# A change to a kernel

A Trainium2 kernel in raw Bass. Each change is traced through the code before it is run; then its result is given, and at the end why.

## The inputs

From the reference program:

~~~python
D_MODEL = 1024
BATCH = 1
SEQ = 256
DEPTH = 1
DILATED_PATTERNS = ((128, 1), (512, 4), (2048, 16))
N_GROUPS = len(DILATED_PATTERNS)
HEADS_PER_GROUP = 4
N_HEADS_A = N_GROUPS * HEADS_PER_GROUP
HEAD_DIM = 128
QKV_WIDTH = N_HEADS_A * HEAD_DIM
ATTN_OUT = HEADS_PER_GROUP * HEAD_DIM
CONV_DIM = D_MODEL
CONV_WIDTH = 31
D_FF = 2816
FFN_CONV_WIDTH = 3
N_BUCKETS = 32
MAX_DISTANCE = 2048
IN_WIDTH = 3 * QKV_WIDTH + 2 * CONV_DIM + 2 * D_MODEL
RMS_EPS = 1e-6
LN_EPS = 1e-5
NEG_INF = -1e30
CHUNK = 64
Q_BLOCK = 128
D_A = D_MODEL // 2
N_A = 64
H_A = D_A // N_A
LORA_W = max(32, int(round(1.8 * D_A ** 0.5 / 32)) * 32)
LORA_A = max(32, int(round(1.8 * D_A ** 0.5 / 32)) * 32)
LORA_G = max(32, int(round(0.6 * D_A ** 0.8 / 32)) * 32)
LNX_EPS = 64e-5
D_B = D_MODEL // 2
HD_B = 64
H_B = D_B // HD_B
D_FF_2 = ((8 * D_MODEL // 3 + 255) // 256) * 256
SHIFT_COLS = 3 * D_A + LORA_W + LORA_A + LORA_G
FOX_COLS = 3 * D_B + H_B
_drawn_inputs = setup_inputs
def setup_inputs(seed=0):
    out = dict(first_inputs(seed))
    for name, value in second_inputs(seed + 1).items():
        if name != "x":
            out[name + "_2"] = value
    return out
def setup_inputs(seed=0):
    import zlib
    import numpy as np
    out = dict(_drawn_inputs(seed))
    spreads = {}
    factors = {'b_gate': 7.942,
     'conv_ln_b': 3.286,
     'ffn_conv_b': 3.199,
     'ffn1_norm_2': 4.361,
     'mix_norm_2': 3.067,
     'rwkv_w_up_2': 8.0,
     'rwkv_a0_2': 8.0,
     'rwkv_k_k_2': 53.776,
     'rwkv_k_a_2': 6.026,
     'rwkv_lnx_g_2': 33.593,
     'rwkv_lnx_b_2': 64.0,
     'fox_f_bias_2': 2.793,
     'fox_q_norm_2': 8.0,
     'fox_k_norm_2': 8.0,
     'ffn2_norm_2': 4.808}
    for name, (base, spread) in spreads.items():
        noise = np.random.default_rng([zlib.crc32(name.encode()), seed]).standard_normal(out[name].shape)
        drawn = base * np.exp(spread * noise) if base else spread * noise
        out[name] = __import__('jax').numpy.asarray(drawn.astype(out[name].dtype))
    for name, factor in factors.items():
        out[name] = (out[name] * factor).astype(out[name].dtype)
    return out
~~~

## The kernel

This version passes the check below. Parts that the changes do not touch are left out, as marked.

~~~python
import math
from contextlib import ExitStack
import numpy as np
import concourse.bass as bass
from concourse import mybir
F32 = mybir.dt.float32
F32R = mybir.dt.float32r
ALU = mybir.AluOpType
ACT = mybir.ActivationFunctionType
AX = mybir.AxisListType
P = 128
T = 256
TT = T // P
D = 1024
NT = D // P
# ... lines 16 to 27 left out
FPAIRS = FT // 2
# ... lines 29 to 39 left out
RING = 3
# ... lines 41 to 62 left out
    def value(self, name):
        return self.count.get(name, 0)
    def one(self, name):
        self.count[name] = self.count.get(name, 0) + 1
        return 1
def block_pair(nc, inp, out, scratch, shifted):
    ctx = ExitStack()
    with ctx:
        S = Signals(nc, ctx)
        def sb(name, shape, dt=F32):
            return ctx.enter_context(nc.sbuf_tensor(name, shape, dt))
        bank = [ctx.enter_context(nc.psum_tensor(f"bank{b}", [P, 512], F32)) for b in range(8)]
# ... lines 75 to 77 left out
        X_hi, X_lo = sb("X_hi", [P, NT, T], F32R), sb("X_lo", [P, NT, T], F32R)
        Y_hi, Y_lo = sb("Y_hi", [P, NT, T], F32R), sb("Y_lo", [P, NT, T], F32R)
        x = sb("x", [P, NT, T])
        sq = sb("sq", [P, 4, 512])
        ident, ones, head_ones = sb("ident", [P, P]), sb("ones", [P, P]), sb("head_ones", [P, P])
        par = sb("par", [P, 5 * P])
        eps = sb("eps", [P, 4])
        rcol, rstd, diag = sb("rcol", [P, 4]), sb("rstd", [P, T]), sb("diag", [P, TT, P])
        ARENA = 18700
        arena = sb("arena", [P, ARENA])
        def region(at, *shape):
            n = int(np.prod(shape))
            assert at + n <= ARENA
            v = arena[:, at:at + n]
            if len(shape) == 2:
                v = v.rearrange("p (a b) -> p a b", a=shape[0])
            if len(shape) == 3:
                v = v.rearrange("p (a b c) -> p a b c", a=shape[0], b=shape[1])
            return v
        def flat(v):
            return v.rearrange("p a b -> p (a b)")
        def pairs(b):
            return bank[b][:, :].rearrange("p (m t) -> p m t", m=2)
        def over(v, n):
            return v[:, None, :].to_broadcast([P, n, v.shape[1]])
        rows, staged = {}, []
        def stage(name, group, row, ap, lo=0):
            rows[name] = group * P + row
            staged.append((group, row, lo, ap))
        at = 0
# ... lines 108 to 114 left out
        at = 0
# ... lines 116 to 128 left out
        at = 2 * P
        for name in ("ffn_conv_w", "conv_dw_w"):
            v = inp[name].rearrange("a k (r c) -> (a k r) c", c=P)
            first, done = at, 0
            while done < v.shape[0]:
                n = min(P - at % P, v.shape[0] - done)
                stage(name, at // P, at % P, v[done:done + n, :])
                at, done = at + n, done + n
            rows[name] = first
        assert at <= 5 * P
        def col(name, t=0, lo=0, hi=P):
            return par[lo:hi, rows[name] + t:rows[name] + t + 1]
# ... lines 141 to 170 left out
        A_END = len(chunks)
        def feed_forward(gate, val, down):
            b0 = len(chunks)
# ... lines 174 to 198 left out
        ffn_at = {}
# ... lines 200 to 202 left out
        B0 = len(chunks)
# ... lines 204 to 222 left out
        ffn_at[2] = feed_forward(lambda i: gate_source(2, i), lambda i: val_source(2, i),
                                 lambda i: down_source(2, i))
        TOTAL = len(chunks)
        LAYER_ENDS = (A_END, ffn_at[1], B0, ffn_at[2], TOTAL)
# ... lines 227 to 231 left out
        v_t = region(6144, TT, QKV)
        c_pad = region(9216, NT, PAD + T)
        s_t = region(9216, 2, 768)
        pT = region(9216 + 1536, 768)
        conv = region(11520, NT, T)
        gate_a = region(13568, NT, T)
        bias_t = region(15616, GROUPS * HPG, T)
        gate_c = sq[:, :, :].rearrange("p q (m t) -> p (q m) t", m=2)
        mixed_a = region(3072, NT, T)
# ... lines 241 to 243 left out
        x_in = region(0, TT, D)
        par_in = region(2048, 5, P)
        u_t = region(0, 2, 2 * T)
        acc = region(1024, 2, 2, T)
        act_t, f_t = region(2048, 2 * T), region(2560, 2 * T)
# ... lines 249 to 255 stand in the diff
        r_s, k_s, v_s = region(6144, HT, T), region(7168, HT, T), region(8192, HT, T)
        kk, rate = region(9216, HT, T), region(10240, HT, T)
# ... lines 258 to 271 left out
        fv = region(8192, TT, HALF)
# ... lines 273 to 281 left out
        bank_of, reads, times = {}, {}, [0] * 3
# ... lines 283 to 336 left out
        def ar_part(k):
            return ar.rearrange("p (c t) (k s) -> p t c k s", c=NCH, k=2)[:, :, :, k, :]
# ... lines 339 to 350 stand in the diff
            def all_to_tokens(src, b):
                for c in range(NCH):
# ... lines 353 to 357 left out
            def head_sums(src):
                for tt in range(TT):
# ... lines 360 to 364 left out
            def turn_factors(src, b):
                for t in range(HT):
                    for tt in range(TT):
                        mm = pe.transpose(bank[b + t // 2][:, t % 2 * T + tt * P:t % 2 * T + (tt + 1) * P],
                                          src[:, 2 * tt + t // 2, t % 2 * P:(t % 2 + 1) * P], ident[:])
# ... lines 370 to 377 stand in the diff
                mm = pe.matmul(bank[6 + t // 2][:, t % 2 * T:t % 2 * T + T], lora_w[0:32, 0, t * P:(t + 1) * P],
                               lora_act[0:32, 0, :], start=True, stop=True)
# ... lines 380 to 384 left out
            columns(B0 + 2)
            columns(B0 + 3)
            pe.wait_ge(S["kk_squared"], 1)
            pe.wait_ge(S["rstd"], state["rstd"])
# ... lines 389 to 579 left out
        def act_mixer(told, act, a, split, square, root, spread, state):
# ... lines 581 to 594 left out
            for ready, b, dst, gain, name in (("decay_in", 6, dec, "rwkv_w0_2", "decay_read"),
                                              ("rate_in", 4, rate, "rwkv_a0_2", "rate_read")):
                act.wait_ge(S[ready], 1)
                for t in range(HT):
                    done = name or "act_step"
                    a.activation(dst[:, t, :], bank[b + t // 2][:, t % 2 * T:t % 2 * T + T], ACT.Sigmoid,
                                 bias=col(gain, t)).then_inc(S[done], told.one(done))
# ... lines 602 to 606 left out
            a.activation(head_col, bank[3][:, 256:272], ACT.Sqrt, bias=eps[:, 3:4], scale=1.0).then_inc(
# ... lines 608 to 617 left out
            a.activation(z, z, ACT.Ln, bias=ones[32:32 + NH, 0:1], scale=1.0).then_inc(
                S["forget_log"], told.one("forget_log"))
            split(B0 + 7)
            act.wait_ge(S["sums"], 1)
            a.activation(flat(dec_prev), flat(dec_prev), ACT.Exp).then_inc(S["decays"], told.one("decays"))
            a.activation(flat(dec), flat(dec_inv), ACT.Exp).then_inc(S["decays"], told.one("decays"))
            a.activation(flat(dec_inv), flat(dec_inv), ACT.Exp, scale=-1.0).then_inc(S["decays"], told.one("decays"))
# ... lines 625 to 630 left out
            for n in range(1, LEVELS + 1):
# ... lines 632 to 637 left out
                if n >= 4:
                    m = B_FOX + n
                    act.wait_ge(S["chunk_used"], m + 1)
# ... lines 641 to 643 left out
                    v[1].then_inc(S[f"bank{bank_of[m]}_read"], 1)
# ... lines 645 to 653 left out
            for k, (src, e) in enumerate(((fq, 0), (fk, 0), (y_t, 2))):
# ... lines 655 to 657 left out
                if k == 0:
                    for m in range(B_FOX, B_FOX + 4):
                        act.wait_ge(S[f"bank{bank_of[m]}_read"], reads[m])
                a.activation(flat(late_sq), flat(src), ACT.Square).then_inc(S["late_squared"], told.one("late_squared"))
                act.wait_ge(S["head_sums"], k + 2)
                a.activation(head_col, bank[3][:, 256:272], ACT.Sqrt, bias=eps[:, e:e + 1], scale=1.0 / HD).then_inc(
                    S["head_root"], told.one("head_root"))
                split(B_GA + k + 2)
            for it in range(FUNITS + 1):
# ... lines 667 to 680 left out
                if it == 2:
                    act.wait_ge(S["y_ready"], 1)
                    a.activation(Y_hi[:, 0:HT, :], y_t, ACT.Copy).then_inc(S["y_hi"], told.one("y_hi"))
                if it:
                    t, i = divmod(it - 1, TT)
                    act.wait_ge(S["f_pv_done"], it)
                    a.activation(Y_hi[:, HT + t, i * P:(i + 1) * P], bank[7][:, 0:P], ACT.Copy).then_inc(
                        S["f_out_hi"], told.one("f_out_hi"))
            for n in range(B_FP, ffn_at[2]):
                split(n + 2)
                if n == B_FP:
                    for g, lo in ((gate_2a, 0), (gate_2b, 4)):
                        for m in range(B_GA + lo, B_GA + lo + 4):
                            act.wait_ge(S[f"bank{bank_of[m]}_read"], reads[m])
                        a.activation(flat(g), flat(g), ACT.Sigmoid).then_inc(S["gate_2"], told.one("gate_2"))
                for p in ((0, 1) if n == B_WO - 1 else (2, 3) if n == B_WO else ()):
                    act.wait_ge(S["mixed"], 4 + p + 1)
                    a.activation(X_hi[:, 2 * p:2 * p + 2, :], gate_2a[:, 2 * p:2 * p + 2, :], ACT.Copy).then_inc(
                        S["mixed_hi"], told.one("mixed_hi"))
        def dve_mixer(told, dve, v, split, diagonals, out_bank, state):
# ... lines 701 to 704 left out
            v.tensor_scalar(q_gain, col("fox_q_norm_2"), HD ** -0.5, None, ALU.mult).then_inc(
# ... lines 706 to 740 left out
            v.tensor_scalar(nabs, z, -1.0, None, ALU.mult).then_inc(S["dve_step"], told.one("dve_step"))
# ... lines 742 to 746 left out
            for t in range(HT):
                v.tensor_scalar(kk[:, t, :], k_s[:, t, :], col("rwkv_k_k_2", t), None, ALU.mult).then_inc(
# ... lines 749 to 759 left out
            dve.wait_ge(S["sums"], told.value("sums"))
# ... lines 761 to 776 left out
            v.tensor_scalar(z, z, 0.0, None, ALU.min).then_inc(S["dve_step"], told.one("dve_step"))
            dve.wait_ge(S["dve_step"], told.value("dve_step"))
            v.tensor_tensor(nabs, nabs, z, ALU.subtract).then_inc(S["dve_step"], told.one("dve_step"))
# ... lines 780 to 786 left out
                v.tensor_tensor(o, o, bank[4 + f][:, :], ALU.mult).then_inc(S["dve_step"], told.one("dve_step"))
# ... lines 788 to 793 left out
            v.tensor_tensor(flat(k_s), flat(k_s), flat(early), ALU.mult).then_inc(S["dve_step"], told.one("dve_step"))
            dve.wait_ge(S["dve_step"], told.value("dve_step"))
            v.tensor_tensor(flat(rate), flat(rate), flat(kk), ALU.mult).then_inc(S["dve_step"], told.one("dve_step"))
# ... lines 797 to 842 left out
            v.tensor_tensor(xt_inv, m_b[:, :, 0:CHUNK], over(levels[:, 0, :], NCH * HT), ALU.mult).then_inc(
                S["dve_step"], told.one("dve_step"))
            dve.wait_ge(S["dve_step"], told.value("dve_step"))
            v.tensor_tensor(xt_inv, xt_inv, over(eye[:], NCH * HT), ALU.add).then_inc(
                S["xt_first"], told.one("xt_first"))
            dve.wait_ge(S["xt_first"], told.value("xt_first"))
            for n in range(1, LEVELS + 1):
                for f in range(2):
                    v.tensor_tensor(half_n[:, f, :].rearrange("p (u s) -> p u s", u=8),
                                    m_b[:, 8 * f:8 * f + 8, 0:CHUNK], over(levels[:, n, :], 8), ALU.mult).then_inc(
# ... lines 853 to 870 left out
                    v.tensor_tensor(state_t, state_t, src, ALU.add).then_inc(S["dve_step"], told.one("dve_step"))
# ... lines 872 to 902 left out
            for it in range(FUNITS + 1):
# ... lines 904 to 932 left out
                if it == 1:
                    for t in range(HT):
                        v.tensor_scalar(y_t[:, t, :], y_t[:, t, :], col("rwkv_lnx_g_2", t),
                                        col("rwkv_lnx_b_2", t), ALU.mult, ALU.add).then_inc(
# ... lines 937 to 944 left out
                if it == 3:
                    dve.wait_ge(S["y_hi"], 1)
                    v.tensor_tensor(Y_lo[:, 0:HT, :], y_t, Y_hi[:, 0:HT, :].bitcast(F32), ALU.subtract).then_inc(
                        S["y_lo"], told.one("y_lo"))
                    dve.wait_ge(S["y_lo"], told.value("y_lo"))
                if it:
                    t, i = divmod(it - 1, TT)
                    dve.wait_ge(S["f_out_hi"], it)
                    v.tensor_tensor(Y_lo[:, HT + t, i * P:(i + 1) * P], bank[7][:, 0:P],
                                    Y_hi[:, HT + t, i * P:(i + 1) * P].bitcast(F32), ALU.subtract).then_inc(
                        S["f_out_lo"], told.one("f_out_lo"))
                    dve.wait_ge(S["f_out_lo"], told.value("f_out_lo"))
            for n in range(B_FP, ffn_at[2]):
                split(n + 2)
                if n == B_FP:
                    dve.wait_ge(S["gate_2"], 1)
                    dve.wait_ge(S["chunk_used"], B_FP)
                    for p in range(4):
                        o = gate_2a[:, 2 * p:2 * p + 2, :]
                        v.tensor_tensor(o, o, pairs(p), ALU.mult).then_inc(S["dve_step"], told.one("dve_step"))
                        dve.wait_ge(S["dve_step"], told.value("dve_step"))
                ps = (0, 1) if n == B_WO - 1 else (2, 3) if n == B_WO else ()
                for p in ps:
                    dve.wait_ge(S["gate_2"], 2)
                    dve.wait_ge(S["chunk_used"], B_WO)
                    ga, gb = gate_2a[:, 2 * p:2 * p + 2, :], gate_2b[:, 2 * p:2 * p + 2, :]
                    v.tensor_tensor(gb, gb, pairs(4 + p), ALU.mult).then_inc(S["dve_step"], told.one("dve_step"))
# ... lines 972 to 980 left out
        def _(sp):
            told = Count()
            def load(n, slot, parts):
                if n >= RING:
                    sp.wait_ge(S["w_lo"], n - 2)
                for src, c0 in parts:
                    k, c = src.shape[1], src.shape[2]
                    dst = raw[slot][:, :].rearrange("p (k c) -> p k c", k=k)[:, :, c0:c0 + c]
                    sp.dma_start(dst, src).then_inc(S[f"w_landed{slot}"], 16)
# ... lines 990 to 997 left out
            sp.wait_ge(S["out_stored"], 16 * 2 * TT)
# ... lines 999 to 1006 left out
        def _(pool):
# ... lines 1008 to 1023 left out
            g.memset(ones[:], 1.0).then_inc(S["pool_step"], told.one("pool_step"))
# ... lines 1025 to 1056 left out
        def _(act):
# ... lines 1058 to 1060 left out
            def split(n):
                if n >= TOTAL:
                    return
                slot = n % RING
                act.wait_ge(S[f"w_landed{slot}"], landed[n])
                if n > 2:
                    act.wait_ge(S["chunk_used"], n - 2)
                a.activation(w_hi[slot][:, :], raw[slot][:, :], ACT.Copy).then_inc(S["w_hi"], told.one("w_hi"))
            def square(p, source):
                if 4 * state["norm"] + p - 3 > 0:
                    act.wait_ge(S["sq_used"], 4 * state["norm"] + p - 3)
                a.activation(sq[:, p, :], source, ACT.Square).then_inc(S["sq_ready"], told.one("sq_ready"))
            def root(e):
                a.activation(small[:, 61:62], ones[:, 0:1], ACT.Sqrt)
                act.wait_ge(S["sq_used"], 4 * state["norm"] + 4)
                a.activation(rcol[:, 2:4], bank[3][:, 256:258], ACT.Sqrt, bias=eps[:, e:e + 1],
                             scale=1.0 / D).then_inc(S["column"], told.one("column"))
                act.wait_ge(S["column"], told.value("column"))
                state["norm"] += 1
            def spread():
                state["spread"] += 1
                act.wait_ge(S["spread"], state["spread"])
                a.activation(rstd[:], bank[3][:, 0:T], ACT.Copy).then_inc(S["rstd"], told.one("rstd"))
                act.wait_ge(S["rstd"], told.value("rstd"))
            def x_scaled(gain, ahead):
                for p in range(4):
                    act.wait_ge(S["x_updated"], 4 * state["upd"] + p + 1)
# ... lines 1088 to 1093 stand in the diff
                split(ahead)
                spread()
            def post_norm(last):
                for p in range(4):
                    if p < 3:
                        act.wait_ge(S["pair_summed"], 3 * LAYER_ENDS.index(last) + p + 1)
                    else:
# ... lines 1101 to 1107 stand in the diff
                act.dma_start(par_in[row:row + n, group, lo:lo + c], ap).then_inc(S["par_landed"], 16)
            act.dma_start(heads[0:BUCKETS, 0:GROUPS * HPG], inp["rel_bias"]).then_inc(S["rel_landed"], 16)
            split(0)
# ... lines 1111 to 1113 left out
            x_scaled("norm_mix_pre", 2)
            def feed(k):
                b0, before = ffn_at[k], FPAIRS * state["ffn"]
                state["ffn"] += 1
                def taps(side, i, done):
                    for m in range(2):
                        a.activation(acc[:, side, m, :], u_t[:, side, m * T:m * T + T], ACT.Identity,
                                     bias=tap_bias(side, i, m), scale=tap(side, i, m, 2)).then_inc(
# ... lines 1122 to 1135 left out
                def f_part(i):
                    act.wait_ge(S["f_ready"], before + i + 1)
                    if i >= 2:
                        act.wait_ge(S["chunk_used"], b0 + 3 * i - 1)
                    a.activation(flat(Y_hi[:, 2 * (i % 2):2 * (i % 2) + 2, :]), f_t, ACT.Copy).then_inc(
# ... lines 1141 to 1159 left out
            for n in range(A_GA):
                if n:
                    split(n + 2)
                if n < A_QKV and n % 2 == 1:
                    act.wait_ge(S[f"bank{bank_of[n]}_read"], reads[n])
# ... lines 1165 to 1167 left out
                if n >= A_QKV + 12:
                    j = n - A_QKV - 12
                    act.wait_ge(S["chunk_used"], n + 1)
# ... lines 1171 to 1174 left out
            for it in range(UNITS + 1):
# ... lines 1176 to 1193 left out
                if it == 1:
                    act.wait_ge(S["mean_summed"], 1)
                    a.activation(rcol[:, 2:4], bank[3][:, 256:258], ACT.Copy, scale=1.0 / D).then_inc(
                        S["column"], told.one("column"))
                    act.wait_ge(S["column"], told.value("column"))
# ... lines 1199 to 1204 left out
                if it:
                    j, i = divmod(it - 1, TT)
                    act.wait_ge(S["pv_done"], it)
                    a.activation(Y_hi[:, j, i * P:(i + 1) * P], bank[3][:, 384:512], ACT.Copy).then_inc(
                        S["attn_hi"], told.one("attn_hi"))
            for n in range(A_AO, A_END):
                split(n + 2)
                if n == A_AO:
                    for t in range(2 * NT):
                        g, name = (gate_a, "gate_a") if t < NT else (gate_c, "gate_c")
                        act.wait_ge(S[f"bank{bank_of[A_GA + t // 2]}_read"], reads[A_GA + t // 2])
                        a.activation(g[:, t % NT, :], g[:, t % NT, :], ACT.Sigmoid,
                                     bias=col("b_gate", t)).then_inc(S[name], told.one(name))
                    act.wait_ge(S["normed"], 1)
                    for r in PW_ROWS:
                        for t in (2 * r, 2 * r + 1):
                            a.activation(conv[:, t, :], conv[:, t, :], ACT.Silu, bias=col("conv_ln_b", t),
                                         scale=col("conv_ln_g", t)).then_inc(S["silu"], told.one("silu"))
                    act.wait_ge(S["silu"], told.value("silu"))
                if n in (A_AO, A_AO + 1):
                    for r in PW_ROWS[:2] if n == A_AO else PW_ROWS[2:]:
                        if n > A_AO:
                            act.wait_ge(S["chunk_used"], A_PW)
                        a.activation(Y_hi[:, 2 * r:2 * r + 2, :], conv[:, 2 * r:2 * r + 2, :], ACT.Copy).then_inc(
                            S["silu_hi"], told.one("silu_hi"))
                if n >= A_WO - 1 and n < A_WO + 1:
                    for p in (0, 1) if n < A_WO else (2, 3):
                        act.wait_ge(S["mixed"], p + 1)
                        a.activation(X_hi[:, 2 * p:2 * p + 2, :], mixed_a[:, 2 * p:2 * p + 2, :], ACT.Copy).then_inc(
                            S["mixed_hi"], told.one("mixed_hi"))
            post_norm(A_END)
            x_scaled("norm_ffn_pre", ffn_at[0] + 2)
            feed(0)
            post_norm(ffn_at[1])
            x_scaled("ffn1_norm_2", ffn_at[1] + 2)
            feed(1)
            x_scaled("mix_norm_2", B0 + 2)
            act_mixer(told, act, a, split, square, root, spread, state)
            x_scaled("ffn2_norm_2", ffn_at[2] + 2)
            feed(2)
            for p in range(4):
                act.wait_ge(S["x_updated"], 4 * state["upd"] + p + 1)
                for t in (2 * p, 2 * p + 1):
                    a.activation(xg[:, t, :], x[:, t, :], ACT.Copy, scale=col("final_norm_2", t)).then_inc(
                        S["xf_ready"], told.one("xf_ready"))
                square(p, flat(x[:, 2 * p:2 * p + 2, :]))
            root(0)
        @block.vector
# ... lines 1253 to 1259 stand in the diff
                slot = n % RING
                dve.wait_ge(S["w_hi"], n + 1)
                v.tensor_tensor(w_lo[slot][:, :], raw[slot][:, :], w_hi[slot][:, :].bitcast(F32),
                                ALU.subtract).then_inc(S["w_lo"], told.one("w_lo"))
            def diagonals(invert=True):
                state["column"] += 1
                dve.wait_ge(S["column"], state["column"])
# ... lines 1267 to 1271 left out
                v.tensor_scalar(diag[:, 0, :], ident[:], rcol[:, c:c + 1], None, ALU.mult).then_inc(
                    S["dve_step"], told.one("dve_step"))
# ... lines 1274 to 1308 stand in the diff
                    else:
                        dve.wait_ge(S["chunk_used"], last)
                    xp = flat(x[:, 2 * p:2 * p + 2, :])
# ... lines 1312 to 1317 stand in the diff
                def convolve(side, i, done, ready):
                    dve.wait_ge(S[ready], i * 2 + 2)
# ... lines 1320 to 1327 left out
                def evacuate(side, i, name):
                    chunk = b0 + side if i == 0 else b0 + 3 * i - 1 + side
                    dve.wait_ge(S["chunk_used"], chunk + 1)
                    dve.wait_ge(S["rstd"], state["rstd"])
                    v.tensor_tensor(u_t[:, side].rearrange("p (m t) -> p m t", m=2), pairs(2 * (i % 2) + side),
                                    over(rstd[:], 2), ALU.mult).then_inc(S[name], told.one(name))
# ... lines 1334 to 1382 left out
            for b in range(4):
                dve.wait_ge(S["x_turned"], b + 1)
                v.tensor_copy(flat(x[:, 2 * b:2 * b + 2, :]), bank[4 + b][:, :]).then_inc(
                    S["x_updated"], told.one("x_updated"))
                dve.wait_ge(S["x_updated"], told.value("x_updated"))
# ... lines 1388 to 1396 left out
            dve.wait_ge(S["table_ready"], told.value("table_ready"))
            r = DILATION[2]
# ... lines 1399 to 1405 stand in the diff
                    t, k = taps_left.pop(0)
                    src, w = c_pad[:, t, k:k + T], col("conv_dw_w", k * NT + t)
                    if k == 0:
                        v.tensor_scalar(conv[:, t, :], src, w, col("conv_dw_b", t), ALU.mult, ALU.add).then_inc(
# ... lines 1410 to 1434 left out
            for it in range(UNITS + 1):
# ... lines 1436 to 1469 left out
                if it == 2:
                    dve.wait_ge(S["spread"], 2)
                    v.tensor_tensor(conv, conv, over(bank[3][:, 0:T], NT), ALU.subtract).then_inc(
# ... lines 1473 to 1476 left out
                if it == 4:
                    dve.wait_ge(S["spread"], 3)
                    v.tensor_tensor(conv, conv, over(bank[3][:, 0:T], NT), ALU.mult).then_inc(
                        S["normed"], told.one("normed"))
                    dve.wait_ge(S["normed"], told.value("normed"))
                if it:
                    j, i = divmod(it - 1, TT)
                    dve.wait_ge(S["attn_hi"], it)
                    v.tensor_tensor(Y_lo[:, j, i * P:(i + 1) * P], bank[3][:, 384:512],
                                    Y_hi[:, j, i * P:(i + 1) * P].bitcast(F32), ALU.subtract).then_inc(
                        S["attn_lo"], told.one("attn_lo"))
                    dve.wait_ge(S["attn_lo"], told.value("attn_lo"))
            for n in range(A_AO, A_END):
                split(n + 2)
                if n in (A_AO, A_AO + 1):
                    for k in (0, 1) if n == A_AO else (2, 3):
                        r = PW_ROWS[k]
                        dve.wait_ge(S["silu_hi"], k + 1)
                        v.tensor_tensor(Y_lo[:, 2 * r:2 * r + 2, :], conv[:, 2 * r:2 * r + 2, :],
                                        Y_hi[:, 2 * r:2 * r + 2, :].bitcast(F32), ALU.subtract).then_inc(
                            S["silu_lo"], told.one("silu_lo"))
                if n == A_PW:
                    dve.wait_ge(S["gate_a"], NT)
                    dve.wait_ge(S["chunk_used"], A_PW)
                    for p in range(4):
                        v.tensor_tensor(mixed_a[:, 2 * p:2 * p + 2, :], gate_a[:, 2 * p:2 * p + 2, :],
                                        pairs(4 + p), ALU.mult).then_inc(S["attn_gated"], told.one("attn_gated"))
                    dve.wait_ge(S["attn_gated"], told.value("attn_gated"))
                    dve.wait_ge(S["gate_c"], NT)
                if n >= A_WO - 1 and n < A_WO + 1:
                    dve.wait_ge(S["chunk_used"], A_WO)
                    ps = (0, 1) if n < A_WO else (2, 3)
                    for p in ps:
                        gc, mp = gate_c[:, 2 * p:2 * p + 2, :], mixed_a[:, 2 * p:2 * p + 2, :]
                        v.tensor_tensor(gc, gc, pairs(p), ALU.mult).then_inc(S["dve_step"], told.one("dve_step"))
                        dve.wait_ge(S["dve_step"], told.value("dve_step"))
                        v.tensor_tensor(mp, mp, gc, ALU.add).then_inc(S["mixed"], told.one("mixed"))
                    for p in ps:
                        mp = mixed_a[:, 2 * p:2 * p + 2, :]
# ... lines 1516 to 1532 stand in the diff
            dve.wait_ge(S["column"], state["column"])
            v.reciprocal(rcol[:, 0:2], rcol[:, 2:4]).then_inc(S["rcol"], told.one("rcol"))
            dve.wait_ge(S["rcol"], told.value("rcol"))
            for t in range(TT):
# ... lines 1537 to 1541 left out
        def _(pe):
            told = Count()
            state = {"norm": 0, "xg": 0, "diagonals": 0, "rstd": 0, "ffn": 0}
            def split_ready(n):
                pe.wait_ge(S["w_lo"], n + 1)
            def three(o, w, x3, start=False, stop=False):
                (wh, wl), (xh, xl) = w, x3
# ... lines 1549 to 1560 stand in the diff
                                   (hi[:, k, :], lo[:, k, :]), start=k == 0 and m == 0, stop=k == NT - 1)
                mm.then_inc(S["chunk_used"], told.one("chunk_used"))
                if fresh:
                    state["xg"] += 1
            def by_tokens(n, slot, b):
                split_ready(n)
                for k in range(NT):
                    wh, wl = (w[slot][:, k * 256:k * 256 + 256] for w in (w_hi, w_lo))
                    for t in range(TT):
                        xh, xl = (h[:, k, t * P:(t + 1) * P] for h in (X_hi, X_lo))
# ... lines 1571 to 1577 stand in the diff
                    steps = [(k, 2 * p + m) for p in range(4) for k in range(2) for m in range(2)]
                for at, (k, o) in enumerate(steps):
                    c = k * D + o * P
                    mm = three(bank[first_bank + o // 2][:, o % 2 * T:o % 2 * T + T],
                               (w_hi[slot][:, c:c + P], w_lo[slot][:, c:c + P]), (hi[:, k0 + k, :], lo[:, k0 + k, :]),
# ... lines 1583 to 1601 stand in the diff
                pe.wait_ge(S["diagonals"], state["diagonals"])
                for t in range(TT):
                    mm = pe.matmul(bank[3][:, t * P:t * P + P], ones[:, :], diag[:, t, :], start=True, stop=True)
                mm.then_inc(S["spread"], told.one("spread"))
            def feed(k):
                b0, before = ffn_at[k], FPAIRS * state["ffn"]
# ... lines 1608 to 1615 stand in the diff
                    by_columns(at + 2, (b0 + 2) % RING, 2 * (1 - parity))
                    if first and i == 0:
                        pe.wait_ge(S["rstd"], state["rstd"])
                    else:
                        pe.wait_ge(S["val_read"], i + before)
                    by_columns(at + 3, b0 % RING, 2 * (1 - parity) + 1)
                    pe.wait_ge(S["f_lo"], i + (before + 1))
                    by_rows(at + 4, (b0 + 1) % RING, 4, Y_hi, Y_lo, 2 * parity, first and i == 0, False)
                body(0, b0, 0, first=True)
                body(1, b0 + 3, 1, first=True)
                with pe.Fori(1, (FPAIRS - 1) // 2) as h:
# ... lines 1627 to 1636 stand in the diff
                for m in range(2):
                    for t in range(TT):
                        mm = pe.transpose(bank[4 + b][:, m * T + t * P:m * T + t * P + P],
# ... lines 1640 to 1652 left out
            for n in range(A_GA):
                b = bank_of[n]
                if reads[n] - 1 > 0:
                    pe.wait_ge(S[f"bank{b}_read"], reads[n] - 1)
# ... lines 1657 to 1669 stand in the diff
                    if it == 0:
                        pe.wait_ge(S["tap_done"], 6 * CONV_W)
                        for b, r in enumerate(all_read(A_GA)):
# ... lines 1673 to 1681 left out
                    pe.wait_ge(S[f"bank{bank_of[n]}_read"], reads[n] - 1)
                    by_columns(n, n % RING, bank_of[n])
                if it == 1:
                    pe.wait_ge(S["tap_done"], NT * CONV_W)
# ... lines 1686 to 1697 left out
                if it == 1:
                    for t in range(NT):
                        for tt in range(TT):
                            mm = pe.matmul(bank[3][:, 256 + tt:257 + tt], conv[:, t, tt * P:(tt + 1) * P],
                                           ones[:, 0:1], start=t == 0 and tt == 0, stop=t == NT - 1,
                                           skip_group_check=True)
# ... lines 1704 to 1725 left out
            for n in range(A_AO, A_END):
                if n < A_PW:
                    pe.wait_ge(S["attn_lo"], UNITS)
                    r = n - A_AO
                    by_rows(n, n % RING, 4, Y_hi, Y_lo, 2 * r, r == 0, r == 1)
                elif n < A_WO:
# ... lines 1732 to 1734 left out
                    pe.wait_ge(S["silu_lo"], k + 1)
                    by_rows(n, n % RING, 0, Y_hi, Y_lo, 2 * PW_ROWS[k], k == 0, k == 3)
# ... lines 1737 to 1743 stand in the diff
            feed(1)
            pe_mixer(told, pe, state, by_columns, by_tokens, by_rows, sum_squares, spread)
            feed(2)
            sum_squares()
            pe.wait_ge(S["xf_ready"], NT)
            for t in range(TT):
                for h in range(2):
                    for f in range(4):
                        mm = pe.transpose(bank[4 + 2 * t + h][:, f * P:(f + 1) * P],
                                          xg[:, 4 * h + f, t * P:(t + 1) * P], ident[:])
# ... lines 1754 to 1773 left out
~~~

## The check

Each version is built for the chip and then run in the instruction-level simulator with its race detector on. The run must end, and the outputs must be finite and agree with the reference within bounds. A version can fail by a data race, a semaphore race, a deadlock, NaN or inf, wrong values, a read of memory that it has not written, or a refusal by the build. The simulator fills memory that was never written with NaN and refuses most reads of bytes that still belong to an earlier tile.

## Change 1, to the kernel above

~~~diff
--- before.py
+++ after.py
@@ -249,7 +249,7 @@
         xg = region(4096, NT, T)
         out_t = region(6144, TT, D)
         glu = region(3072, 2, 2, 2 * T)
-        tmp = region(6144, 2 * T)
+        gained = region(6144, 4, 2 * T)
         ar = region(0, NCH * HT, 2 * CHUNK)
         bonus, g_out = region(2048, HT, T), region(3072, HT, T)
         b_dec, k_dec = region(4096, HT, T), region(5120, HT, T)
@@ -339,12 +339,12 @@
         def head(v, h, *rest):
             return v[(slice(HD * h, HD * (h + 1)), *rest)]
         def pe_mixer(told, pe, state, by_columns, by_tokens, by_rows, sum_squares, spread):
-            def columns(n, fresh=False, tokens=False):
+            def columns(n, fresh=False, tokens=False, midway=None):
                 pe.wait_ge(S[f"bank{bank_of[n]}_read"], reads[n] - 1)
                 if tokens:
                     by_tokens(n, n % RING, bank_of[n])
                 else:
-                    by_columns(n, n % RING, bank_of[n], fresh=fresh)
+                    by_columns(n, n % RING, bank_of[n], fresh=fresh, midway=midway)
             def to_tokens(src, c, t, h, o):
                 return pe.matmul(o, head(src, h, t, slice(c * CHUNK, (c + 1) * CHUNK)),
                                  head(ident, h, slice(HD * h, HD * (h + 1))), start=True, stop=True)
@@ -370,8 +370,7 @@
                 mm.then_inc(S["factors_turned"], told.one("factors_turned"))
             columns(B0, fresh=True)
             sum_squares()
-            spread()
-            columns(B0 + 1)
+            columns(B0 + 1, midway=spread)
             pe.wait_ge(S["lora_landed"], 64)
             pe.wait_ge(S["lora_act"], 3)
             for t in range(HT):
@@ -1088,6 +1087,7 @@
                     for t in (2 * p, 2 * p + 1):
                         a.activation(X_hi[:, t, :], x[:, t, :], ACT.Copy, scale=col(gain, t)).then_inc(
                             S["xg_hi"], told.one("xg_hi"))
+                for p in range(4):
                     square(p, flat(x[:, 2 * p:2 * p + 2, :]))
                 state["upd"] += 1
                 root(0)
@@ -1101,7 +1101,7 @@
                         act.wait_ge(S["chunk_used"], last)
                     square(p, bank[4 + p][:, :])
                 root(0)
-                spread()
+                state["spread"] += 1
             act.wait_ge(S["par_cleared"], 1)
             for group, row, lo, ap in staged:
                 n, c = ap.shape
@@ -1253,7 +1253,7 @@
         def _(dve):
             told = Count()
             v = nc.vector
-            state = {"column": 0, "rstd": 0, "xg": 0, "ffn": 0}
+            state = {"column": 0, "rstd": 0, "spread": 0, "xg": 0, "ffn": 0}
             def split(n):
                 if n >= TOTAL:
                     return
@@ -1274,35 +1274,47 @@
                 v.tensor_scalar(diag[:, 1, :], ident[:], rcol[:, c + 1:c + 2], None, ALU.mult).then_inc(
                     S["diagonals"], told.one("diagonals"))
                 dve.wait_ge(S["diagonals"], told.value("diagonals"))
-            def x_low(gain):
-                for t in range(NT):
+            def x_low_pair(p, gain):
+                for t in (2 * p, 2 * p + 1):
                     dve.wait_ge(S["xg_hi"], state["xg"] * NT + t + 1)
                     v.scalar_tensor_tensor(out=X_lo[:, t, :], in0=x[:, t, :], scalar=col(gain, t),
                                            in1=X_hi[:, t, :].bitcast(F32), op0=ALU.mult,
                                            op1=ALU.subtract).then_inc(S["xg_lo"], told.one("xg_lo"))
+            def x_norm():
                 state["xg"] += 1
                 diagonals()
                 state["rstd"] += 1
+                state["spread"] += 1
             def out_bank(n, dst, other=None):
                 b = bank_of[n]
                 dve.wait_ge(S["chunk_used"], n + 1)
                 dve.wait_ge(S["rstd"], state["rstd"])
                 v.tensor_tensor(dst, pairs(b), over(rstd[:], 2), ALU.mult).then_inc(S[f"bank{b}_read"], 1)
                 dve.wait_ge(S[f"bank{b}_read"], reads[n])
-            def post_norm(gain):
+            def post_norm(gain, norms_before, next_gain):
+                for p in range(4):
+                    dve.wait_ge(S["sq_ready"], 4 * norms_before + p + 1)
+                    for m in range(2):
+                        v.tensor_scalar(gained[:, p, m * T:m * T + T], bank[4 + p][:, m * T:m * T + T],
+                                        col(gain, 2 * p + m), None, ALU.mult).then_inc(
+                            S["dve_step"], told.one("dve_step"))
                 diagonals()
-                state["rstd"] += 1
-                dve.wait_ge(S["rstd"], state["rstd"])
+                state["spread"] += 1
+                dve.wait_ge(S["spread"], state["spread"])
                 for p in range(4):
-                    for m in range(2):
-                        v.scalar_tensor_tensor(out=tmp[:, m * T:m * T + T], in0=bank[4 + p][:, m * T:m * T + T],
-                                               scalar=col(gain, 2 * p + m), in1=rstd[:], op0=ALU.mult,
-                                               op1=ALU.mult).then_inc(S["dve_step"], told.one("dve_step"))
-                        dve.wait_ge(S["dve_step"], told.value("dve_step"))
+                    v.tensor_tensor(pairs(4 + p), gained[:, p, :].rearrange("p (m t) -> p m t", m=2),
+                                    over(bank[3][:, 0:T], 2), ALU.mult).then_inc(
+                        S["dve_step"], told.one("dve_step"))
+                    dve.wait_ge(S["dve_step"], told.value("dve_step"))
                     xp = flat(x[:, 2 * p:2 * p + 2, :])
-                    v.tensor_tensor(xp, xp, tmp[:], ALU.add).then_inc(S["x_updated"], told.one("x_updated"))
+                    v.tensor_tensor(xp, xp, bank[4 + p][:, :], ALU.add).then_inc(
+                        S["x_updated"], told.one("x_updated"))
                     dve.wait_ge(S["x_updated"], told.value("x_updated"))
-            def residual(last, scale, first_bank=4):
+                    if p:
+                        x_low_pair(p - 1, next_gain)
+                x_low_pair(3, next_gain)
+                x_norm()
+            def residual(last, scale, next_gain=None, first_bank=4):
                 for p in range(4):
                     if p < 3:
                         dve.wait_ge(S["pair_summed"], 3 * LAYER_ENDS.index(last) + p + 1)
@@ -1312,6 +1324,11 @@
                     v.scalar_tensor_tensor(out=xp, in0=bank[first_bank + p][:, :], scalar=scale, in1=xp,
                                            op0=ALU.mult, op1=ALU.add).then_inc(S["x_updated"], told.one("x_updated"))
                     dve.wait_ge(S["x_updated"], told.value("x_updated"))
+                    if p and next_gain:
+                        x_low_pair(p - 1, next_gain)
+                if next_gain:
+                    x_low_pair(3, next_gain)
+                    x_norm()
             def feed(k):
                 b0, before = ffn_at[k], FPAIRS * state["ffn"]
                 state["ffn"] += 1
@@ -1399,7 +1416,9 @@
             v.tensor_copy(table[0:HPG, 2, r - 1:T:r], bank[3][0:HPG, r - 1:T:r]).then_inc(
                 S["table_ready"], told.one("table_ready"))
             dve.wait_ge(S["table_ready"], told.value("table_ready"))
-            x_low("norm_mix_pre")
+            for p in range(4):
+                x_low_pair(p, "norm_mix_pre")
+            x_norm()
             taps_left = [(2 * p + m, k) for p in range(NT // 2) for k in range(CONV_W) for m in range(2)]
             def convolve(count):
                 for _ in range(min(count, len(taps_left))):
@@ -1516,17 +1535,14 @@
                         dve.wait_ge(S["mixed_hi"], p + 1)
                         v.tensor_tensor(X_lo[:, 2 * p:2 * p + 2, :], mp, X_hi[:, 2 * p:2 * p + 2, :].bitcast(F32),
                                         ALU.subtract).then_inc(S["mixed_lo"], told.one("mixed_lo"))
-            post_norm("norm_mix_post")
-            x_low("norm_ffn_pre")
+            state["spread"] += 2
+            post_norm("norm_mix_post", 2, "norm_ffn_pre")
             feed(0)
-            post_norm("norm_ffn_post")
-            x_low("ffn1_norm_2")
+            post_norm("norm_ffn_post", 4, "ffn1_norm_2")
             feed(1)
-            residual(B0, 0.5)
-            x_low("mix_norm_2")
+            residual(B0, 0.5, "mix_norm_2")
             dve_mixer(told, dve, v, split, diagonals, out_bank, state)
-            residual(ffn_at[2], 1.0, first_bank=0)
-            x_low("ffn2_norm_2")
+            residual(ffn_at[2], 1.0, "ffn2_norm_2", first_bank=0)
             feed(2)
             residual(TOTAL, 0.5)
             state["column"] += 1
@@ -1549,12 +1565,14 @@
                 pe.matmul(o, wh, xh, start=start, stop=False, skip_group_check=True)
                 pe.matmul(o, wh, xl, start=False, stop=False, skip_group_check=True)
                 return pe.matmul(o, wl, xh, start=False, stop=stop, skip_group_check=True)
-            def by_columns(n, slot, b, source=None, fresh=False):
+            def by_columns(n, slot, b, source=None, fresh=False, midway=None):
                 split_ready(n)
                 hi, lo = source or (X_hi, X_lo)
                 for k in range(NT):
                     if fresh:
                         pe.wait_ge(S["xg_lo"], state["xg"] * NT + k + 1)
+                    if midway and k == 3:
+                        midway()
                     for m in range(2):
                         c = k * 256 + m * P
                         mm = three(bank[b][:, m * T:m * T + T], (w_hi[slot][:, c:c + P], w_lo[slot][:, c:c + P]),
@@ -1571,7 +1589,7 @@
                         mm = three(bank[b][:, t * T:t * T + T], (xh, xl), (wh, wl), start=k == 0 and t == 0,
                                    stop=k == NT - 1)
                 mm.then_inc(S["chunk_used"], told.one("chunk_used"))
-            def by_rows(n, slot, first_bank, hi, lo, k0, first, last, final=False):
+            def by_rows(n, slot, first_bank, hi, lo, k0, first, last, final=False, sums=False):
                 split_ready(n)
                 steps = [(k, o) for k in range(2) for o in range(NT)]
                 if final:
@@ -1583,19 +1601,26 @@
                                start=first and k == 0 and o % 2 == 0, stop=last and k == 1)
                     if final and at in (3, 7, 11):
                         mm.then_inc(S["pair_summed"], 1)
+                    if sums and at in (8, 12):
+                        sum_pair(at // 4 - 2)
                 mm.then_inc(S["chunk_used"], told.one("chunk_used"))
+                if sums:
+                    sum_pair(2)
+                    sum_pair(3)
+            def sum_pair(p):
+                if p == 0 and state["rstd"] > 0:
+                    pe.wait_ge(S["rstd"], state["rstd"])
+                pe.wait_ge(S["sq_ready"], 4 * state["norm"] + p + 1)
+                for m in range(2):
+                    for t in range(TT):
+                        mm = pe.matmul(bank[3][:, 256 + t:257 + t], sq[:, p, m * T + t * P:m * T + t * P + P],
+                                       ones[:, 0:1], start=p == 0 and m == 0 and t == 0,
+                                       stop=p == 3 and m == 1, skip_group_check=True)
+                mm.then_inc(S["sq_used"], told.one("sq_used"))
+                state["norm"] += p == 3
             def sum_squares():
-                if state["rstd"] > 0:
-                    pe.wait_ge(S["rstd"], state["rstd"])
                 for p in range(4):
-                    pe.wait_ge(S["sq_ready"], 4 * state["norm"] + p + 1)
-                    for m in range(2):
-                        for t in range(TT):
-                            mm = pe.matmul(bank[3][:, 256 + t:257 + t], sq[:, p, m * T + t * P:m * T + t * P + P],
-                                           ones[:, 0:1], start=p == 0 and m == 0 and t == 0,
-                                           stop=p == 3 and m == 1, skip_group_check=True)
-                    mm.then_inc(S["sq_used"], told.one("sq_used"))
-                state["norm"] += 1
+                    sum_pair(p)
             def spread(copied=True):
                 state["diagonals"] += 1
                 state["rstd"] += copied
@@ -1608,8 +1633,7 @@
                 state["ffn"] += 1
                 by_columns(b0, b0 % RING, 0, fresh=True)
                 sum_squares()
-                spread()
-                by_columns(b0 + 1, (b0 + 1) % RING, 1)
+                by_columns(b0 + 1, (b0 + 1) % RING, 1, midway=spread)
                 def body(i, at, parity, first=False):
                     if not first or i == 1:
                         pe.wait_ge(S["gate_read"], i + before)
@@ -1627,10 +1651,9 @@
                     for parity in range(2):
                         body(h * 2 + parity, h * 6 + (b0 + 3 * parity), parity)
                 pe.wait_ge(S["f_lo"], before + FPAIRS)
-                by_rows(b0 + 32, (b0 + 32) % RING, 4, Y_hi, Y_lo, 0, False, True, final=True)
+                by_rows(b0 + 32, (b0 + 32) % RING, 4, Y_hi, Y_lo, 0, False, True, final=True, sums=k == 0)
             def post_norm():
-                sum_squares()
-                spread()
+                spread(False)
             pe.wait_ge(S["ident_ready"], 1)
             pe.wait_ge(S["x_landed"], 16)
             for b in range(4):
@@ -1657,13 +1680,12 @@
                 if n == 2:
                     pe.wait_ge(S["table_ready"], GROUPS)
                 if n < A_QKV + 12:
-                    by_columns(n, n % RING, b, fresh=n == 0)
+                    by_columns(n, n % RING, b, fresh=n == 0, midway=spread if n == 1 else None)
                 else:
                     by_tokens(n, n % RING, b)
                 if n == 0:
                     pe.wait_ge(S["table_ready"], GROUPS)
                     sum_squares()
-                    spread()
             for it in range(UNITS + 1):
                 if it < UNITS:
                     j, i = divmod(it, TT)
@@ -1737,7 +1759,7 @@
                 else:
                     r = n - A_WO
                     pe.wait_ge(S["mixed_lo"], r + 1)
-                    by_rows(n, n % RING, 4, X_hi, X_lo, 2 * r, r == 0, r == 3, final=r == 3)
+                    by_rows(n, n % RING, 4, X_hi, X_lo, 2 * r, r == 0, r == 3, final=r == 3, sums=r == 3)
             post_norm()
             feed(0)
             post_norm()
~~~

### Trace

1. Hunks in order.
   - `tmp` (6144, 512 words) becomes `gained` (6144, 4 x 512 words).
   - `columns` and `by_columns` gain `midway`, called at k == 3; the mixer, `feed` and A chunk 1 now call `spread` there.
   - ACT `x_scaled`: all X_hi copies precede the squares.
   - ACT `post_norm`: no copy to `rstd`; only `state["spread"] += 1`.
   - DVE: new `state["spread"]`; `x_low` is split into `x_low_pair` and `x_norm`. `post_norm` writes `gained`, reads bank 3, writes banks 4 to 7. `residual` interleaves `x_low_pair`. Callers follow, with `state["spread"] += 2`.
   - PE: `by_rows(sums=True)` calls `sum_pair` at 8 and 12 and twice after the chunk; `post_norm` is `spread(False)`; the last A and first two FFN tails are affected through `sums`.

2. Space of `gained`: words 6144 to 8191, inside 18700. Named neighbours are `v_t` (6144 to 9215), `out_t`, `r_s` and `k_s`. `v_t` feeds attention, finished before chunk A_AO ("pv_done" and "attn_lo" precede it). `r_s` and `k_s` belong to the later mixer, `out_t` to the end. Feed buffers `u_t`, `acc`, `act_t`, `f_t` end at 3072; `glu` and `mixed_a` end at 5120. The left-out region lines cannot be checked; no printed live buffer overlaps.

3. ACT order in `x_scaled`. X_hi waits `x_updated` for each pair, then squares wait `sq_used >= 4*norm + p - 3`. PE needs all `xg_lo` before `sum_squares`, and DVE supplies those from `xg_hi` alone. No cycle here.

4. `midway`. Does chunk b0+1 need something that only follows the spread? `split_ready(b0+1)` needs DVE's split. ACT root waits `sq_used`, posted after chunk b0, not b0+1. If DVE splits b0+1 only after `diagonals()`, that still needs only root. ACT `split(ahead)` waits `chunk_used` b0+1, which means chunk b0 finished. PE at k == 3 then waits `diagonals`, which arrives. The spread writes bank 3 while bank 1 accumulates: `first_mm` clears bits only in its own bank. For A chunk 1 and B0+1 the bank number comes from left-out lines; `times = [0] * 3` fits three banks, but this is not proved.
   In `feed`, the first use of bank 3 as a value bank sits behind `pe.wait_ge(S["rstd"], state["rstd"])`, and `state["rstd"]` was raised inside the midway spread. Closed.

5. Sums inside `by_rows`. With `final`, each pair takes four steps, so `pair_summed` fires at 3, 7, 11. At 8 PE waits for square 0, whose ACT side needs `pair_summed` from step 3; at 12 square 1 needs step 7. Pairs 2 and 3 come after `chunk_used`, which ACT needs for p = 3. Could ACT still be stuck in a split? The last split before `post_norm(A_END)` is A_END+1, waiting `chunk_used >= A_END - 1`, met by chunk A_END-2. The feed tail is left out, but the b0+35 split belongs to the following `x_scaled`. Bank 3 at the feed's tail: unit 9 used banks 2 and 3, unit 10 banks 0 and 1, and `f_lo >= before + FPAIRS` comes first. Closed.

6. Counters. DVE spread: first `x_norm` 1, `+= 2` gives 3 (mean and deviation; the printed waits are 2 and 3), post norm 4, `x_norm` 5, FFN post 6. PE posts one per `spread`: 1, 2, 3, 4, 5, 6. ACT adds one in `post_norm`, so its next wait is 5. `sq_ready`: norms are x, conv, mix-post (index 2), ffn-pre (3), ffn-post (4); `norms_before` 2 and 4 agree. `rstd` counts x norms only on all three engines: PE uses `spread(False)`, DVE raises it in `x_norm`, ACT in `spread`. `sum_pair` raises `norm` only at p == 3.

7. DVE `post_norm`. `gained` reads bank 4+p after square p, which followed `pair_summed` p or the whole chunk; PE and ACT are then on other banks. The `gained` writes signal `dve_step` with no immediate wait. Are they complete before being read? `diagonals()` ends with a wait on its later increment from the same strict FIFO engine, and PE then waits for that too before the spread. The passing code relies on the same form: diag[:, 0] is covered by the `diagonals` increment. Then `pairs(4 + p)` is written from SBUF `gained` and bank 3: one PSUM input and an fp32 output, both legal by the Trainium skill's PSUM page. The addition `xp + bank[4 + p]` follows a `dve_step` wait and again has one PSUM input.

8. The removed copy also removed an `rstd` wait between the spread and the next write of bank 3. That write is `sum_squares` after fresh `by_columns(b0)`, which waits for all eight `xg_lo`. Pair 2's and 3's lows follow the p = 3 read of bank 3. ACT's root read of 256:258 preceded `diagonals`. Ordered.

9. Interleaved lows. At p = 1 DVE waits `xg_hi` 2, supplied after `x_updated` 1 by ACT, which is already in `x_scaled`. PE may now start a fresh chunk while the residual still reads later banks. `feed` writes bank 0; in `residual(ffn_at[2], first_bank=0)` bank 0 was read at p = 0, before any low. Sums reach bank 3 only after all lows. For B0 the residual reads banks 4 to 7, and the first chunk's bank is unseen (step 4); banks 6 and 7 would be the hazard.
   X_lo overwrite during the last WO chunk: pairs 0 and 1 are written while PE finishes. In the A loop the last chunk reads k0 = 6; the B loop is left out, but `mixed_lo` in pairs matches. Pair 2 is written after the p = 3 wait on `chunk_used`, pair 3 later still. In A, lows come after the spread.

10. `diag` and `rcol` reuse: the next root needs `sq_used`, posted by PE after the preceding spread in program order. `gate_c` aliases `sq`; the first post-norm square needs the last A chunk, which waited `mixed_lo` 4. Both hold.

11. No printed line shows a failure. Riskiest is bank 3 read by DVE in place of the `rstd` copy, closed by the fresh waits on `xg_lo`; what stays unseen is the bank of chunks 1, B0 and B0+1. The forecast is a pass.

Verdict before the run: it passes the check (chance of passing: 84 in 100).

### Result

The version passed the check. It also gave the right result on a Trainium2 chip.

## Why change 1 passed

A near version failed with a data race:

~~~text
PsumBankConflict: PSUM bank conflict (core 0): DVE READ(bank4) and the earlier Activation READ(bank4) both use PSUM bank 4, partitions 0-31, and nothing orders them: the earlier instruction is Activation instruction #177 and engine DVE is only synchronized with Activation instructions through #176.
Prior Instruction I-928 : ACT Activation wait:S[sq_used]>=5 out=[dt.float32@sq_set:[[2048, 128], [1, 512]]] in=[dt.float32@bank4_set:[[512, 128], [1, 512]], 0, 1, 0] func=ActivationFunctionType.Square  update:S[sq_ready]++1
[cut]
~~~

From that version to this one:

~~~diff
--- before.py
+++ after.py
@@ -1292,10 +1292,7 @@
                 v.tensor_tensor(dst, pairs(b), over(rstd[:], 2), ALU.mult).then_inc(S[f"bank{b}_read"], 1)
                 dve.wait_ge(S[f"bank{b}_read"], reads[n])
-            def post_norm(gain, last, next_gain):
+            def post_norm(gain, norms_before, next_gain):
                 for p in range(4):
-                    if p < 3:
-                        dve.wait_ge(S["pair_summed"], 3 * LAYER_ENDS.index(last) + p + 1)
-                    else:
-                        dve.wait_ge(S["chunk_used"], last)
+                    dve.wait_ge(S["sq_ready"], 4 * norms_before + p + 1)
                     for m in range(2):
                         v.tensor_scalar(gained[:, p, m * T:m * T + T], bank[4 + p][:, m * T:m * T + T],
@@ -1540,7 +1537,7 @@
                                         ALU.subtract).then_inc(S["mixed_lo"], told.one("mixed_lo"))
             state["spread"] += 2
-            post_norm("norm_mix_post", A_END, "norm_ffn_pre")
+            post_norm("norm_mix_post", 2, "norm_ffn_pre")
             feed(0)
-            post_norm("norm_ffn_post", ffn_at[1], "ffn1_norm_2")
+            post_norm("norm_ffn_post", 4, "ffn1_norm_2")
             feed(1)
             residual(B0, 0.5, "mix_norm_2")
~~~

The easiest place to break was the new DVE `post_norm`. It reads `bank[4 + p]` into `gained`, while ACT's `square(p, bank[4 + p][:, :])` reads the same bank. PE's `pair_summed` releases ACT and cannot also order DVE against ACT. The line that keeps it right is `dve.wait_ge(S["sq_ready"], 4 * norms_before + p + 1)`, because `sq_ready` rides on the Square itself, so the wait is met when that read has completed.

The near version waited on `pair_summed` (and `chunk_used` for the last pair), so both engines could start on one bank together. Its message shows this: the earlier Activation is the Square with `wait:S[sq_used]>=5`. With `4 * state["norm"] + p - 3`, that is norm 2 and p = 0. DVE was ordered only through Activation #176, while the Square is #177. The new wait for that pair is 4 * 2 + 0 + 1 = 9, this Square's own increment. The DVE read is likely the first `v.tensor_scalar(gained...)`, since the message prints no DVE instruction.

The deciding rule comes from the message and from the Trainium skill's PSUM page: two engines must not use one bank and quadrant at once, reads against reads included. That page measures ScalarE-read with VectorE-read raising `PSUM_COLLISION`. The near version on a chip: not run.

The trace in hindsight. The forecast was right. Step 7 decided it, saying `gained` reads bank 4+p "after square p", but it did not quote the `sq_ready` wait that gives this order. Step 11 then named bank 3 as riskiest; the near run failed on bank 4.

Step 1 is false in "first two FFN tails": `sums=k == 0` reaches only `feed(0)`. Step 4 is false in "waits `chunk_used` b0+1, which means chunk b0 finished": `split(b0 + 2)` waits n - 2 = b0, so chunk b0 - 1 finished.

Steps 2, 4, 5, 6 and 9 rest partly on left-out lines: region neighbours, the banks of chunks 1, B0 and B0+1, the feed's tail splits, the conv norm's counts, and the second block's WO loop. The result settles these doubts for this version, with a right result on the chip.

To carry over. When a change lets a second engine read a PSUM bank as soon as its producer finishes, check for another engine released by the same signal to read that bank, and look for a wait on that reader's own completion.
